# A change to a kernel

A Trainium2 kernel in raw Bass. Each change is traced through the code before it is run; then its result is given, and at the end why.

## The inputs

From the reference program:

~~~python
D_MODEL = 1024
BATCH = 1
SEQ = 512
DEPTH = 2
GRID_W = 64
CTX_LEN = 256
HEAD_DIM = 64
ROPE_BASE = 10000.0
EPS = 1e-6
NEG = -1e30
A_Q_HEADS = D_MODEL // (2 * HEAD_DIM)
A_KV_HEADS = 2
WINDOW = 128
BLOCK = 128
B_DV = 128
B_DK = 64
B_HEADS = D_MODEL // (2 * B_DV)
GATE_RANK = 16
GATE_TAU = 16.0
GLA_CHUNK = 64
C_HEADS = D_MODEL // HEAD_DIM
NA_ROWS = 8
NA_COLS = 16
NA_QCOLS = 16
NA_KCOLS = 32
D_FF = -(-8 * D_MODEL // (3 * 256)) * 256
A_Q = A_Q_HEADS * HEAD_DIM
A_KV = A_KV_HEADS * HEAD_DIM
B_QK = B_HEADS * B_DK
B_V = B_HEADS * B_DV
AB_SIZES = (A_Q, A_KV, A_KV, B_QK, B_QK, B_V, B_V, GATE_RANK, GATE_RANK)
AB_SPLITS = [int(s) for s in np.cumsum(AB_SIZES)[:-1]]
AB_IN = int(sum(AB_SIZES))
AB_OUT = A_Q + B_V
N_EVEN = (DEPTH + 1) // 2
N_ODD = DEPTH // 2
kernel_name = "hybrid_window_gla_natten_dit_block"
_drawn_inputs = setup_inputs
def setup_inputs(seed: int = 0) -> dict:
    key = jax.random.key(seed)
    ks = jax.random.split(key, 24)
    f32 = jnp.float32
    nrm = lambda k, shape, fan_in: jax.random.normal(k, shape, f32) * fan_in ** -0.5
    gain = lambda k, shape: 1.0 + 0.02 * jax.random.normal(k, shape, f32)
    return {
        "x": jax.random.normal(ks[0], (BATCH, SEQ, D_MODEL), f32),
        "c": jax.random.normal(ks[1], (BATCH, D_MODEL), f32),
        "ctx": jax.random.normal(ks[2], (BATCH, CTX_LEN, D_MODEL), f32),
        "c_ctx": jax.random.normal(ks[3], (D_MODEL,), f32),
        "w_mod": 0.5 * nrm(ks[4], (DEPTH, D_MODEL, 6 * D_MODEL), D_MODEL),
        "b_mod": 0.02 * jax.random.normal(ks[5], (DEPTH, 6 * D_MODEL), f32),
        "g_mix_pre": gain(ks[6], (DEPTH, D_MODEL)),
        "g_mix_post": gain(ks[7], (DEPTH, D_MODEL)),
        "g_ffn_pre": gain(ks[8], (DEPTH, D_MODEL)),
        "g_ffn_post": gain(ks[9], (DEPTH, D_MODEL)),
        "w_ffn_in": nrm(ks[10], (DEPTH, D_MODEL, 2 * D_FF), D_MODEL),
        "w_ffn_out": nrm(ks[11], (DEPTH, D_FF, D_MODEL), D_FF),
        "ab_w_in": nrm(ks[12], (N_EVEN, D_MODEL, AB_IN), D_MODEL),
        "ab_w_out": nrm(ks[13], (N_EVEN, AB_OUT, D_MODEL), AB_OUT),
        "a_sink": jax.random.normal(ks[14], (N_EVEN, A_Q_HEADS), f32),
        "gla_gate_f_w": nrm(ks[15], (N_EVEN, GATE_RANK, B_QK), GATE_RANK),
        "gla_gate_f_b": 0.1 * jax.random.normal(ks[16], (N_EVEN, B_QK), f32),
        "gla_gate_b_w": nrm(ks[17], (N_EVEN, GATE_RANK, B_QK), GATE_RANK),
        "gla_gate_b_b": 0.1 * jax.random.normal(ks[18], (N_EVEN, B_QK), f32),
        "gla_norm_g": gain(ks[19], (N_EVEN, B_V)),
        "na_w_in": nrm(ks[20], (N_ODD, D_MODEL, 3 * D_MODEL), D_MODEL),
        "na_w_out": nrm(ks[21], (N_ODD, D_MODEL, D_MODEL), D_MODEL),
        "na_rel_bias": 0.1 * jax.random.normal(ks[22], (N_ODD, C_HEADS, 2 * NA_ROWS - 1, 2 * NA_COLS - 1), f32),
    }
def setup_inputs(seed=0):
    import zlib
    import numpy as np
    out = dict(_drawn_inputs(seed))
    spreads = {}
    factors = {'g_mix_pre': 4.401,
     'g_mix_post': 7.03,
     'g_ffn_pre': 5.18,
     'g_ffn_post': 7.042,
     'a_sink': 64.0,
     'gla_gate_f_b': 5.285,
     'gla_gate_b_b': 6.475,
     'gla_norm_g': 8.0,
     'na_rel_bias': 8.0}
    for name, (base, spread) in spreads.items():
        noise = np.random.default_rng([zlib.crc32(name.encode()), seed]).standard_normal(out[name].shape)
        drawn = base * np.exp(spread * noise) if base else spread * noise
        out[name] = __import__('jax').numpy.asarray(drawn.astype(out[name].dtype))
    for name, factor in factors.items():
        out[name] = (out[name] * factor).astype(out[name].dtype)
    return out
~~~

## The kernel

This version passes the check below. Parts that the changes do not touch are left out, as marked.

~~~python
from contextlib import ExitStack
import numpy as np
import concourse.bass as bass
from concourse import mybir
F32, F32R, BF16 = mybir.dt.float32, mybir.dt.float32r, mybir.dt.bfloat16
ALU, ACT = mybir.AluOpType, mybir.ActivationFunctionType
AX = mybir.AxisListType.X
P = 128
D = 1024
KT = D // P
SEQ, CTX = 512, 256
LT, CT = SEQ // P, CTX // P
NT = LT + CT
TOK = SEQ + CTX
DFF = 2816
FT = DFF // P
FH = FT // 2
# ... lines 18 to 36 left out
VR = AKV + 2 * RANK
def near_runs(t):
    return {0: [(0, 4)], LT - 1: [(2 * t, 2), (2 * t - 2, 2)]}.get(t, [(2 * t, 3), (2 * t - 1, 1)])
def constants():
# ... lines 41 to 53 left out
    col = lambda i: 8 * (i // 64) + i % 8
# ... lines 55 to 64 left out
def weight_units(a):
# ... lines 66 to 73 left out
    def ffn_in(name, l, js):
        begin(name)
        for j in js:
            fm(a["w_ffn_in"][l], [(0, j * P, P)])
            fm(a["w_ffn_in"][l], [(0, DFF + j * P, P)])
    def rows(name, w, ks):
# ... lines 80 to 103 left out
    ffn_in("fi0C", 0, range(FT))
    rows("fo0C", a["w_ffn_out"][0], range(FT))
# ... lines 106 to 110 left out
    for k in range(KT):
        tm(w, k, [(0, 2 * D, D)])
    begin("v1C")
    for k in range(KT):
        tm(w, k, [(0, 2 * D, D)])
    rows("out1L", a["na_w_out"][0], range(KT))
    for half in range(2):
        ffn_in(("fi1L", half), 1, range(FH * half, FH * half + FH))
        rows(("fo1L", half), a["w_ffn_out"][1], range(FH * half, FH * half + FH))
# ... lines 120 to 122 left out
def projection_steps():
    rows = {(0, 0): 3, (0, 1): 3, (1, 0): 2, (1, 1): 2, (2, 0): 2, (2, 1): 2, (3, 0): 2}
    steps, m = {}, 3 * KT
    for at, n in rows.items():
        steps.setdefault(at, []).append(("rows", list(range(m, m + n))))
# ... lines 128 to 142 left out
def modulation_plan(start):
    hooks, before = {}, {}
    def spread(phase, at, first, last, unit_of, lead):
        todo = list(range(first, last))
# ... lines 147 to 152 left out
    half = [start["fi0L", h] for h in range(2)]
    spread(("fi0L", 0), range(3, 11), 5 * KT, 8 * KT, lambda j: half[0] + 2 * j, 5)
    spread(("fi0L", 1), range(1, 9), 8 * KT, 11 * KT, lambda j: half[1] + 2 * j, 5)
# ... lines 156 to 181 left out
def build(nc, a, out):
# ... lines 183 to 194 left out
    for name, n in (("fi0C", 2 * FT), ("fo0C", FT), ("v1C", KT)):
# ... lines 196 to 198 left out
    with ExitStack() as ctx:
        def sb(name, shape, dt=F32, scope=ctx):
            return scope.enter_context(nc.sbuf_tensor(name, shape, dt))
        x_res = sb("x_res", [P, NT, D])
# ... lines 203 to 208 left out
            state = sb("state", [P, 11, 4, P], scope=early)
        with ExitStack() as early:
            sb("before", [P, D], scope=early)
            rel = sb("rel", [P, 2, 8, BIAS_RUN], scope=early)
            on1 = sb("on1", [P, 2 * P], scope=early)
# ... lines 214 to 219 stand in the diff
        junk = sb("junk", [P, D], BF16)
        ident = sb("ident", [P, P])
        near_b = sb("near_b", [P, LT, 2 * P], BF16)
        window_b = sb("window_b", [P, 7 * P], BF16)
        tri = sb("tri", [P, 2, P])
# ... lines 225 to 229 left out
        gate_col = sb("gate_col", [P, 4, 2, KT])
# ... lines 231 to 246 left out
        with ExitStack() as s1:
# ... lines 248 to 264 left out
            with ExitStack() as s2:
                sb("fence1", [P, D], scope=s2)
# ... lines 267 to 274 left out
        with ExitStack() as s1:
            hid_hi = sb("hid_hi", [P, FH * SEQ], F32R, scope=s1)
            hid_lo = sb("hid_lo", [P, FH * SEQ], F32R, scope=s1)
            y_half = sb("y_half", [P, LT, D], scope=s1)
# ... lines 279 to 282 left out
        with ExitStack() as s1:
            c_q = sb("c_q", [P, KT, SEQ], scope=s1)
            c_k = sb("c_k", [P, KT, TOK], scope=s1)
            c_v = sb("c_v", [P, NT, D], scope=s1)
# ... lines 287 to 292 left out
        PS = ctx.enter_context(nc.psum_tensor("ps", [P, 8, 512], F32))
        def ps(bank, lo, hi, p0=0, p1=P):
            return PS[p0:p1].rearrange("p b n -> p (b n)")[:, bank * 512 + lo:bank * 512 + hi]
        def sem(name):
            return ctx.enter_context(nc.semaphore(name))
        landed = [sem(f"w_landed{i}") for i in range(RAW)]
        mod_landed = [sem(f"mod_landed{i}") for i in range(MOD_SPARE + MOD_HOLD)]
        (consts_in, par_in, x_in, gw_zero, gw_in, rel_in, stored) = map(sem, (
            "consts_in", "par_in", "x_in", "gw_zero", "gw_in", "rel_in", "stored"))
        gl_min, gl_av, r_out, r_turned, r_in, rope_in = map(sem, ("gl_min", "gl_av", "r_out", "r_turned", "r_in", "rope_in"))
        ident_in, masks_done, c_zero = sem("ident_in"), sem("masks_done"), sem("c_zero")
        w_lo_dve, mod_used, pre_half = sem("w_lo_dve"), sem("mod_used"), sem("pre_half")
# ... lines 305 to 311 stand in the diff
            "post_y", "post_ssq", "post_ms", "post_rs", "post_n", "post_x"))
        (v_act, v_dve, fe_act, fe_dve, rope_m, rope_done, bo_done, fe1_act) = map(sem, (
            "v_act", "v_dve", "fe_act", "fe_dve", "rope_m", "rope_done", "bo_done", "fe1_act"))
        (ff_silu, ff_full, ff_hi, ff_lo, half_done) = map(sem, ("ff_silu", "ff_full", "ff_hi", "ff_lo", "half_done"))
        at_b, v_mixed = sem("at_b"), sem("v_mixed")
        (at_sa, at_sb, at_r, at_m, at_p, at_ta, at_tb, at_t5, at_ea, at_eb, at_e5, at_o) = map(sem, (
            "at_sa", "at_sb", "at_r", "at_m", "at_p", "at_ta", "at_tb", "at_t5", "at_ea", "at_eb", "at_e5", "at_o"))
        (at_shift, at_sink, at_den, at_rinv, at_rr, at_rc, at_on, at_hi, at_lo) = map(sem, (
            "at_shift", "at_sink", "at_den", "at_rinv", "at_rr", "at_rc", "at_on", "at_hi", "at_lo"))
        (gl_z, gl_abs, gl_exp, gl_ln, gl_la, gl_cum, gl_eq, gl_ek, gl_dec, gl_q, gl_k, gl_kt, gl_ktc) = map(sem, (
            "gl_z", "gl_abs", "gl_exp", "gl_ln", "gl_la", "gl_cum", "gl_eq", "gl_ek", "gl_dec", "gl_q", "gl_k",
            "gl_kt", "gl_ktc"))
        (gl_ds, gl_u, gl_s, gl_att, gl_msk, gl_o, gl_ssq, gl_ms, gl_rs, gl_on, gl_f, gl_full, gl_hi, gl_lo) = map(
            sem, ("gl_ds", "gl_u", "gl_s", "gl_att", "gl_msk", "gl_o", "gl_ssq", "gl_ms", "gl_rs", "gl_on", "gl_f",
                  "gl_full", "gl_hi", "gl_lo"))
        TM = [("v0", 6), ("out0L", 4), ("out0C", 2), (("fo0L", 0), 4), (("fo0L", 1), 4), ("fo0C", 2), ("v1L", 4),
              ("v1C", 2), ("out1L", 4), (("fo1L", 0), 4), (("fo1L", 1), 4)]
# ... lines 329 to 332 left out
        PRE = {"mix0": 0, "ffn0L": 6, "ffn0C": 10, "mix1": 12, "ffn1L": 18}
        POST = {"out0L": 0, "out0C": 4, "fo0L": 6, "fo0C": 10, "out1L": 12, "fo1L": 16}
        FI = {("fi0L", 0): 0, ("fi0L", 1): FH, "fi0C": 2 * FH, ("fi1L", 0): 4 * FH, ("fi1L", 1): 5 * FH}
# ... lines 336 to 357 left out
        def mod_place(m):
# ... lines 359 to 361 left out
            return mod_early[:, n, :] if n < MOD_RING else \
                (gate_b[:, 1, :], xs[:, 0, :], xs[:, 1, :], full[:].rearrange("p k n -> p (k n)"))[n - MOD_RING]
# ... lines 364 to 368 left out
        def mod_load(eng, m):
# ... lines 370 to 373 left out
            eng.dma_start(mod_place(m), a["w_mod"][l, k * P:(k + 1) * P, i * D:(i + 1) * D])\
# ... lines 375 to 377 left out
        for phase in (("fi0L", 0), ("fi0L", 1), "fi0C"):
# ... lines 379 to 383 left out
        def in0_rows(i, half):
            return [m for name, x in in0_steps.get((i, half), ()) if name == "rows" for m in x]
        def row_place(b):
            if b in (3, 4):
                return att_m[:, b % 2, 0:256]
            return gate_b[:, b % 2, 0:256] if b < 3 else mod_row[:, b % 2, :]
# ... lines 390 to 400 left out
        def bcast(ap, n):
            return bass.AP(ap.tensor, ap.offset, [list(x) for x in ap.ap] + [[0, n]])
# ... lines 403 to 417 left out
                return (dst.rearrange("p (b r c) -> p r b c", b=8, c=8), src.rearrange("p (r b c) -> p r b c", b=8, c=8))
            return dst, src
        def rel_load(g, part=0):
            b, r = divmod(part, 8)
            p = 64 * b + 8 * r
# ... lines 423 to 430 stand in the diff
                     "fo0C": (pre_lo, PRE["mix1"] + LT)}
        def post_place(name, i):
            return x_res[:, LT + i % 2, :] if name in ("out1L", "fo1L") else full[:].rearrange("p k n -> p (k n)")
        def post_add(eng, name, i, t):
            eng.wait_ge(post_n, POST[name] + i + 1)
            eng.tensor_tensor(x_res[:, t, :], x_res[:, t, :], post_place(name, i), ALU.add).then_inc(post_x, 1)
        posts_before = {"mix0": 0, "ffn0L": 4, "ffn0C": 6, "ffn1L": 0}
        PRE_MOD = {"mix0": (0, 0), "ffn0L": (3, 1), "ffn0C": (3, 1), "mix1": (6, 2), "ffn1L": (9, 3)}
        def pre_bank(name, n):
            if name == "ffn1L":
                return 2 * (n - PRE[name])
            return {"mix0": 2, "ffn0L": 0}.get(name, 4) + 2 * (n % 2)
        def tm_bank(name, i):
            return {"out0L": (4, 6, 0, 2), "out0C": (4, 6), "v1C": (4, 6)}.get(name, (0, 2, 4, 6))[i]
        def free_full(eng, name, i):
# ... lines 446 to 450 left out
            if name == "ffn1L":
# ... lines 452 to 464 left out
        def _(sync):
            sync.dma_start(ident[:], a["k_ident"]).then_inc(ident_in, 16)
# ... lines 467 to 516 left out
            for t in L_TILES:
                sync.wait_ge(post_x, POST["fo1L"] + t + 1)
# ... lines 519 to 521 left out
        def _(pool):
# ... lines 523 to 536 left out
            def pre(name, i):
                n = PRE[name] + i
                root(ssq_pre[:, n:n + 1], ms_pre[:, n:n + 1], rs_pre[:, n:n + 1], D, n, pre_ssq, pre_ms, pre_rs)
# ... lines 540 to 548 left out
            pool.wait_ge(w_used, sp("out0L"))
# ... lines 550 to 557 left out
            for i in range(LT):
                post("out0L", i)
                if i == 2:
                    pre("ffn0L", 0)
                    feed(sp("out0C") + 1)
            feed(sp("out0C") + 2)
            for i in range(1, LT):
                pre("ffn0L", i)
                feed(sp("out0C") + i + 2)
            feed(sp(("fi0L", 0)) + RING - 1)
            for i in range(CT):
                post("out0C", i)
# ... lines 570 to 572 left out
            for j in range(LT + 1):
                if j < LT:
                    post("fo0L", j)
                    post_add(pool, "fo0L", j, j)
# ... lines 577 to 579 left out
            for i in range(CT):
                post("fo0C", i)
# ... lines 582 to 587 left out
            for p, (t, g, f) in enumerate(PAIRS[1]):
                if p % 2 == 0 and 0 < p <= 2 * RING:
                    feed(sp("out1L") + p // 2 - 1)
                if p == 0:
                    pool.wait_ge(rel_in, 16 * 32)
                for x in range(2):
# ... lines 594 to 596 left out
                    for first, n in near_runs(t):
                        top = BIAS_RUN - 1 - 8 * (first - 2 * t + 2)
                        run = rel[:, g, 7 - (2 * f + x), top:top + 1]
                        run = bass.AP(run.tensor, run.offset, [list(run.ap[0]), [-8, n], [-BIAS_ROW, 8], [-1, 8]])
# ... lines 601 to 604 left out
                if p < 4:
# ... lines 606 to 608 left out
                    u, rows = (2, 0, 3, 1)[p], slice(0, 64) if p % 2 == 0 else slice(64, P)
                    pool.wait_ge(at_b, 2 * (p + 1))
                    pool.tensor_copy(v_mix[rows, p // 2, :], c_v[rows, u, :]).then_inc(v_mixed, 1)
                    pool.wait_ge(v_mixed, p + 1)
            feed(sp("out1L") + 7)
            for i in range(LT):
                post("out1L", i)
                if i:
                    pre("ffn1L", i - 1)
            feed(sp(("fi1L", 0)))
            pre("ffn1L", LT - 1)
            feed(sp(("fi1L", 0)) + 1)
            feed(sp(("fo1L", 1)) + FH - 1)
            for i in range(LT):
                post("fo1L", i)
        @block.scalar
        def _(act):
# ... lines 626 to 632 left out
            def feed(s):
                while fed[0] <= min(s, n_units - 1):
# ... lines 635 to 639 left out
                    act.activation(w_hi[:, u % RING, 0:width], w_raw[:, u % RAW, 0:width],
                                   ACT.Copy).then_inc(w_hi_done, 1)
                    fed[0] += 1
            def mod_copy(b):
                act.wait_ge(mod_used, KT * (b + 1))
                if b >= 2:
                    act.wait_ge(mod_turned, b - 1)
                act.activation(row_place(b), ps(mod_bank(b), 0, 256), ACT.Copy).then_inc(mod_copied, 1)
# ... lines 648 to 651 left out
            def pre_high(name, i, tiles):
                n, t = PRE[name] + i, tiles[i]
                lc, (b, j) = int(t >= LT), PRE_MOD[name]
                act.wait_ge(pre_tr, n + 1)
                free_full(act, name, i)
                act.wait_ge(mod_der, 2 * j + 1)
                act.wait_ge(mod_done, b + 1)
                for k in range(KT // 2):
                    last = act.activation(*turned(name, t, k, n), ACT.Identity, bias=mod_col[:, b, lc, k:k + 1], scale=pre_a[:, j, lc, k:k + 1])
# ... lines 661 to 663 left out
                act.activation(tile_of(h_hi, name, t), full_tile(name, t), ACT.Copy).then_inc(pre_hi, 1)
            def post_square(name, i, k_units=None):
                n = POST[name] + i
                if k_units is None:
                    act.wait_ge(post_y, n_y[name] + i + 1)
                    src = y_half[:, i, :]
                else:
# ... lines 671 to 682 stand in the diff
                    f = f0 + j
                    feed(s + 2 * j + RING - 1)
                    act.wait_ge(w_used, s + 2 * j + 1)
                    if f >= 2:
                        act.wait_ge(ff_full, f - 1)
                    act.activation(silu_g[:, f % 2, 0:width], ps(2 * (f % 2), 0, width), ACT.Silu)\
                        .then_inc(ff_silu, 1)
                    feed(s + 2 * j + RING)
                    act.wait_ge(ff_full, f + 1)
                    act.activation(hid_hi[:, j * width:(j + 1) * width], hid_f[:, f % 2, 0:width], ACT.Copy)\
                        .then_inc(ff_hi, 1)
                    feed(s + 2 * j + RING + 1)
                    if hooks and j in hooks:
                        hooks[j]()
                    for m in mod_next.get((name, j), ()):
                        mod_load(act, m)
            def attention(layer, meanwhile):
                pairs, q0, c0 = PAIRS[layer], PAIR0[layer], CHUNK0[layer]
                prob = (prob0, prob1)[layer]
                def evacuate(p):
# ... lines 703 to 706 left out
                    act.activation(turned_probs(layer, p)[:, 0, 0:m], ps(4, 0, m), ACT.Copy).then_inc(at_ea, 1)
                    if s_cols(layer, p) > m:
                        act.wait_ge(at_t5, fifths(layer, p))
                        act.activation(turned_probs(layer, p)[:, :, m:m + P],
                                       ps(4, 0, 2 * P).rearrange("p (x n) -> p x n", x=2), ACT.Copy).then_inc(at_e5, 1)
# ... lines 712 to 719 left out
                def inverse_rows(c):
# ... lines 721 to 723 left out
                    act.activation(mixed_out(layer), ps(6 + (c0 + c) % 2, 2 * P, 4 * P), ACT.Copy).then_inc(at_rc, 1)
                def high(c):
# ... lines 726 to 728 left out
                    if layer == 0:
                        act.activation(h_hi[:, f:f + 2, t * P:(t + 1) * P], src, ACT.Copy).then_inc(at_hi, 1)
                        return
                    for i in range(2):
                        dst, order = group_out(layer, t, g, f + i)
                        last = act.activation(dst(h_hi), order(src[:, i]), ACT.Copy)
# ... lines 735 to 764 left out
            mod_copy(0)
            mod_copy(1)
# ... lines 767 to 771 left out
            for t in range(NT):
                wait_tm(act, "v0", t, KT)
                act.activation(b_v[:, t, :], ps(t, 0, BV), ACT.Copy).then_inc(v_act, 1)
            mod_copy(2)
            def in0_unit(i):
                act.wait_ge(w_used, sp("in0") + i + 1)
                lat, con = ps(2 * (i % 2), 0, SEQ), ps(2 * (i % 2) + 1, 0, CTX)
                if i >= 8:
                    dst = a_k if i == 8 else a_q[:, i - 9]
                    act.activation(dst[:, SEQ:], con, ACT.Copy).then_inc(fe_act, 1)
                    return
                if i < 2:
                    dst, fn, scale = b_k[:, i], ACT.Copy, 1.0
                    if i == 0:
                        act.wait_ge(masks_done, 1)
                elif i < 4:
                    dst, fn, scale = b_q[:, i - 2], ACT.Copy, SCALE
# ... lines 789 to 798 left out
            def gla_square(t):
                act.wait_ge(gl_o, t + 1)
# ... lines 801 to 803 left out
            for i in range(13):
                feed(sp("in0") + i + 2)
                if i == 1:
# ... lines 807 to 812 left out
                    mod_copy(3)
# ... lines 814 to 817 left out
                if i == 3:
                    mod_copy(4)
# ... lines 820 to 823 left out
                in0_unit(i)
                if i == 1:
                    gla_decay(0)
                    gla_decay(1)
                if i == 2:
# ... lines 829 to 836 stand in the diff
                if i == 2:
                    feed(sp("out0C") + 1)
                    pre_square("ffn0L", 0, L_TILES, (post_x, POST["out0L"] + 1))
            feed(sp("out0C") + 2)
            for i in range(1, LT):
                pre_square("ffn0L", i, L_TILES, (post_x, POST["out0L"] + i + 1))
                feed(sp("out0C") + i + 2)
            for i in range(LT):
                pre_high("ffn0L", i, L_TILES)
                feed(sp("out0C") + i + 6)
            feed(sp(("fi0L", 0)) + RING - 1)
            for i in range(CT):
                post_square("out0C", i, KT)
            for i in range(CT):
# ... lines 851 to 859 stand in the diff
                                      pre_square("mix1", i - 1, L_TILES, (post_x, POST["fo0L"] + i)) if i else None))
                     for j in range(LT + 1)}
# ... lines 862 to 867 stand in the diff
            for i in range(CT):
                pre_square("mix1", LT + i, range(NT), (post_x, POST["fo0C"] + i + 1))
            feed(sp("qk1") + RING - 1)
            for i in range(16):
                s = sp("qk1") + i
# ... lines 873 to 877 left out
                if KT <= i < KT + 4:
                    for part in range(8 * (i - KT), 8 * (i - KT) + 8):
                        act.dma_start(*rel_load(part // 16, part % 16)).then_inc(rel_in, 16)
                if i < KT:
                    act.activation(c_q[:, i, :], ps(bank, 0, SEQ), ACT.Copy, scale=SCALE).then_inc(fe1_act, 1)
# ... lines 883 to 892 stand in the diff
                    act.activation(c_v[:, t, :], ps(tm_bank(name, i), 0, D), ACT.Copy).then_inc(v_act, 1)
                feed(sp(name) + KT + RING - 1)
            feed(sp("v1C") + 1)
            layer1_values("v1L", L_TILES)
            feed(sp("v1C") + 7)
            attention(1, lambda: layer1_values("v1C", C_TILES))
            feed(sp("out1L") + 7)
            for i in range(LT):
                post_square("out1L", i, KT)
                if i:
                    pre_square("ffn1L", i - 1, L_TILES, (post_x, POST["out1L"] + i))
            pre_high("ffn1L", 0, L_TILES)
            feed(sp(("fi1L", 0)))
            pre_square("ffn1L", 3, L_TILES, (post_x, POST["out1L"] + 4))
            pre_high("ffn1L", 1, L_TILES)
# ... lines 908 to 914 stand in the diff
            for i in range(LT):
                post_square("fo1L", i)
        @block.vector
        def _(dve):
            def pre_scale(name, i, tiles):
# ... lines 920 to 925 left out
            def pre_modulate(name, i, tiles):
                n, lc, (b, j) = PRE[name] + i, int(tiles[i] >= LT), PRE_MOD[name]
                dve.wait_ge(pre_tr, n + 1)
                free_full(dve, name, i)
                dve.wait_ge(mod_der, 2 * j + 1)
                dve.wait_ge(mod_done, b + 1)
                for k in range(KT // 2, KT):
                    last = dve.tensor_scalar(*turned(name, tiles[i], k, n), pre_a[:, j, lc, k:k + 1], mod_col[:, b, lc, k:k + 1], ALU.mult, ALU.add)
# ... lines 934 to 943 left out
                    pre_modulate(name, i, tiles)
                    if 2 <= i + 2 < len(tiles):
                        pre_scale(name, i + 2, tiles)
                    pre_low(name, i, tiles)
            def post_norm(name, i, t, k_units=None):
# ... lines 949 to 955 stand in the diff
                    dve.wait_ge(*full_free[name])
                dve.scalar_tensor_tensor(post_place(name, i), src, rs_post[:, n:n + 1], gate_b[:, lc, :], ALU.mult,
                                         ALU.mult).then_inc(post_n, 1)
                if name != "fo0L":
                    post_add(dve, name, i, t)
            def take_half(name, k_units):
                for i in range(LT):
                    wait_tm(dve, name, i, k_units)
                    dve.tensor_copy(y_half[:, i, :], ps(2 * i, 0, D)).then_inc(half_done, 1)
            def add_half(name, short, i, k_units):
                wait_tm(dve, name, i, k_units)
                dve.wait_ge(half_done, LT * (1 + (short == "fo1L")))
                dve.tensor_tensor(y_half[:, i, :], y_half[:, i, :], ps(2 * i, 0, D), ALU.add).then_inc(post_y, 1)
            def modulation(b):
# ... lines 970 to 972 left out
                bias = bass.AP(bias.tensor, bias.offset, [list(bias.ap[0]), [0, 2], [1, KT]])
                rows = ps(column_bank(b), 0, 256).rearrange("p (j g v) -> p v g j", j=2, g=4)[:, 0:2]
                dve.tensor_tensor(mod_col[:, b].rearrange("p v (g j) -> p v g j", j=2), rows,
# ... lines 976 to 981 left out
                gain = bass.AP(gain.tensor, gain.offset, [list(gain.ap[0]), [0, 2], [1, KT]])
                dve.wait_ge(mod_done, b + 1)
                if i in (1, 4):
                    dve.scalar_tensor_tensor(pre_a[:, 2 * l + which], mod_col[:, b], 1.0, gain, ALU.add,
                                             ALU.mult).then_inc(mod_der, 1)
                else:
                    dve.tensor_tensor(gate_col[:, 2 * l + which], mod_col[:, b], gain, ALU.mult).then_inc(mod_der, 1)
# ... lines 989 to 994 left out
            def ffn_in(name, n_js, width, hooks=None):
                s, f0 = sp(name), FI[name]
                for j in range(n_js):
                    f = f0 + j
                    dve.wait_ge(w_used, s + 2 * j + 2)
                    dve.wait_ge(ff_silu, f + 1)
                    if f >= 2:
                        dve.wait_ge(ff_lo, f - 1)
                    dve.tensor_tensor(hid_f[:, f % 2, 0:width], silu_g[:, f % 2, 0:width],
                                      ps(2 * (f % 2) + 1, 0, width), ALU.mult).then_inc(ff_full, 1)
                    if by_dve[s]:
                        feed(s + 2 * j + 1 + RING)
                    dve.wait_ge(ff_hi, f + 1)
                    dve.tensor_tensor(hid_lo[:, j * width:(j + 1) * width], hid_f[:, f % 2, 0:width],
                                      hid_hi[:, j * width:(j + 1) * width].bitcast(F32), ALU.subtract)\
                        .then_inc(ff_lo, 1)
                    if hooks and j in hooks:
                        hooks[j]()
                    if by_dve[s]:
                        feed(s + 2 * j + 2 + RING)
            def attention(layer):
# ... lines 1016 to 1050 left out
                def shift(c):
# ... lines 1052 to 1054 left out
                    heads = bass.AP(heads.tensor, heads.offset, [list(heads.ap[0]), [1, 2], [4, 2]])
# ... lines 1056 to 1119 left out
            rows = [ps(6 + b, 0, 3 * VR).rearrange("p (t n) -> p t n", t=3) for b in range(2)]
            for b in range(2):
                dve.tensor_copy(r_tok[:, 3 * b:3 * b + 3, :], rows[b][:, :, AKV:VR]).then_inc(r_out, 1)
            for b in range(2):
                dve.tensor_copy(a_v[:, 3 * b:3 * b + 3, :], rows[b][:, :, 0:AKV]).then_inc(v_dve, 1)
# ... lines 1125 to 1301 left out
            for i in range(LT):
                add_half(("fo1L", 1), "fo1L", i, FH)
                if i:
                    post_norm("fo1L", i - 1, i - 1)
            post_norm("fo1L", LT - 1, LT - 1)
        @block.tensor
        def _(pe):
            readers = {}
            def claim(*banks):
                for b in banks:
                    for s, v in readers.pop(b, ()):
                        pe.wait_ge(s, v)
            def read_by(banks, *who):
                for b in banks:
                    readers[b] = who
# ... lines 1317 to 1381 left out
            def modulation_rows(todo):
                for m in todo:
                    b, k = divmod(m, KT)
                    bank = mod_bank(b)
                    if k == 0:
                        claim(bank)
# ... lines 1388 to 1393 left out
                    if k == KT - 1:
                        read_by((bank,), (mod_copied, b + 1))
            def modulation_columns(b):
                bank = column_bank(b)
                claim(bank)
                pe.wait_ge(mod_copied, b + 1)
                for j in range(2):
                    mm = pe.transpose(ps(bank, j * P, (j + 1) * P), row_place(b)[:, j * P:(j + 1) * P], ident[:])
                mm.then_inc(mod_turned, 1)
                read_by((bank,), (mod_done, b + 1))
            def pre_turn(name, tiles):
                for i in tiles:
                    n = PRE[name] + i
                    b = pre_bank(name, n)
                    claim(b, b + 1)
                    pe.wait_ge(pre_xs, n + 1)
                    for k in range(KT):
# ... lines 1411 to 1427 stand in the diff
                    f = f0 + j
                    if j == 0 and halves:
                        for half in range(2):
                            pe.wait_ge(pre_lo, PRE[halves] + (half + 1) * LT // 2)
                            for up in range(2):
                                bank = 2 * (f % 2) + up
                                if half == 0:
                                    claim(bank)
                                at, n = half * width // 2, width // 2
                                fm_unit(s + up, [(ps(bank, at, at + n), col0 + at, n)], half == 1)
                                read_by((bank,), (ff_full, f + 1) if up else (ff_silu, f + 1))
                        continue
                    for up in range(2):
                        bank = 2 * (f % 2) + up
                        claim(bank)
                        fm_unit(s + 2 * j + up, [(ps(bank, 0, width), col0, width)])
                        read_by((bank,), (ff_full, f + 1) if up else (ff_silu, f + 1))
                    if hooks and j in hooks:
                        hooks[j]()
                    modulation_rows(mod_hooks.get((name, j), ()))
# ... lines 1448 to 1453 left out
            def attention(layer, start):
                pairs, q0, c0 = PAIRS[layer], PAIR0[layer], CHUNK0[layer]
                prob = (prob0, prob1)[layer]
                def scores(p):
# ... lines 1458 to 1460 left out
                    claim(*banks[0], *banks[1])
                    runs = [key_runs(layer, t, x) for x in range(2)]
                    for i in range(len(runs[0])):
                        for x in range(2):
                            rows = slice(64 * x, 64 * x + 64)
                            if layer == 0:
                                q, kk = a_q[rows, f, t * P:(t + 1) * P], a_k[rows]
                            else:
                                q, kk = c_q[rows, 4 * g + f, t * P:(t + 1) * P], c_k[rows, 4 * g + f]
                            at, col, width = runs[x][i]
                            mm = pe.matmul(ps(scores_bank(layer, p, x), at, at + width), q, kk[:, col:col + width],
# ... lines 1472 to 1474 left out
                    for x in range(2):
                        read_by(banks[x], (at_r, 2 * (q0 + p) + x + 1))
# ... lines 1477 to 1482 left out
                def turns(p):
                    n = s_cols(layer, p) // P
                    for x in range(2):
                        pe.wait_ge(at_p, 2 * (q0 + p) + x + 1)
                        claim(4 + x)
                        for j in range(min(n, 4)):
                            mm = pe.transpose(ps(4 + x, j * P, (j + 1) * P), probs(p, x, j), ident[:])
                        (mm.then_inc(at_ta, 1) if x == 0 else mm.then_inc(at_tb, 1))
                    read_by((4,), (at_ea, q0 + p + 1))
                    read_by((5,), (at_eb, q0 + p + 1))
                    if n > 4:
                        claim(4)
                        for x in range(2):
                            mm = pe.transpose(ps(4, x * P, (x + 1) * P), probs(p, x, 4), ident[:])
                        mm.then_inc(at_t5, 1)
                        read_by((4,), (at_e5, fifths(layer, p)))
# ... lines 1499 to 1507 left out
                def values(p):
                    t, g, f = pairs[p]
                    bank, at = 6 + (c0 + p // 2) % 2, P * (p % 2)
                    if p % 2 == 0:
                        claim(bank)
# ... lines 1513 to 1526 left out
                def norms(c):
                    bank = 6 + (c0 + c) % 2
                    pe.wait_ge(at_rinv, c0 + c + 1)
                    for i in range(2):
                        for x in range(2):
                            r = sm[:, (c0 + c) % 2, 3, 2 * i + x:2 * i + x + 1]
                            mm = pe.matmul(ps(bank, (2 + i) * P, (3 + i) * P, 64 * x, 64 * x + 64),
                                           bass.AP(r.tensor, r.offset, [list(r.ap[0]), [0, 64]]), ident[:],
# ... lines 1535 to 1552 left out
            pe.transpose(ps(6, 0, 96), par_rows[0:96, 0, :], ident[0:96, 0:96]).then_inc(par_turned, 1)
            pe.transpose(ps(7, 0, 84), par_rows[0:84, 1, :], ident[0:84, 0:84]).then_inc(par_turned, 1)
# ... lines 1555 to 1570 left out
            for t in range(NT):
                read_by((t,), (v_act, t + 1))
            read_by((6, 7), (v_dve, 2))
            pe.wait_ge(r_out, 2)
            claim(2, 6)
            for t in range(NT):
                mm = pe.matmul(ps(*(6, t * P, (t + 1) * P) if t < LT else (2, (t - LT) * P, (t - LT + 1) * P), 0, 32),
                               r_tok[:, t, :], ident[:], start=True, stop=True)
            mm.then_inc(r_turned, 1)
            read_by((2, 6), (r_in, 1))
            modulation_rows(range(2 * KT, 3 * KT))
            def gla_z(n):
                bank, t = 4 + n % 2, GLA_TILES[n]
                claim(bank)
# ... lines 1585 to 1588 left out
                read_by((bank,), (gl_abs, n + 1))
            def gla_cum(n):
                bank = (4, 5, 4, 5, 6, 4)[n]
                claim(bank)
# ... lines 1593 to 1597 left out
                read_by((bank,), (gl_ek, n + 1))
            def gla_keys(n):
                bank, t = (5, 6, 4, 5, 6, 4)[n], GLA_TILES[n]
                claim(bank)
                pe.wait_ge(gl_k, n + 1)
                for m in range(4):
                    mm = pe.transpose(ps(bank, m * P, (m + 1) * P), kg[:, m, t * P:(t + 1) * P], ident[:])
                mm.then_inc(gl_kt, 1)
                read_by((bank,), (gl_ktc, n + 1))
            def gla_change(i):
                claim(4 + i % 2, 6 + i % 2)
                if i == 0:
                    pe.wait_ge(gl_ktc, NT)
                for hh in range(2):
                    for m in range(4):
                        bank = 4 + 2 * (m // 2) + i % 2
                        chunk = (f_order, b_order)[m // 2][i]
                        t, rows = chunk // 2, slice(64 * (chunk % 2), 64 * (chunk % 2) + 64)
                        head = 2 * (m % 2) + hh
                        mm = pe.matmul(ps(bank, (m % 2) * P, (m % 2 + 1) * P, 64 * hh, 64 * hh + 64),
                                       kg_t[rows, t, m * P + 64 * hh:m * P + 64 * hh + 64],
                                       b_v[rows, t, head * P:(head + 1) * P], start=True, stop=True)
                mm.then_inc(gl_ds, 1)
                read_by((4 + i % 2, 6 + i % 2), (gl_u, i + 1))
            def gla_scores(t):
                claim(4, 5)
# ... lines 1624 to 1626 left out
                for d in range(2):
                    for h in range(4):
                        m, rows = 2 * d + h // 2, slice(64 * (h % 2), 64 * (h % 2) + 64)
                        mm = pe.matmul(ps(4 + h % 2, (2 * d + h // 2) * P, (2 * d + h // 2 + 1) * P), kg[rows, m, cols],
                                       qg[rows, m, cols], start=True, stop=True)
                mm.then_inc(gl_att, 1)
                read_by((4, 5), (gl_msk, t + 1))
            def gla_out(t):
                claim(6, 7)
# ... lines 1636 to 1644 left out
                for d in range(2):
                    for half in range(2):
                        chunk = 2 * t + half
                        i = (f_order, b_order)[d].index(chunk)
                        for h in range(4) if i else ():
                            m, rows = 2 * d + h // 2, slice(64 * (h % 2), 64 * (h % 2) + 64)
                            mm = pe.matmul(ps(6 + h % 2, (h // 2) * P, (h // 2 + 1) * P, 64 * half, 64 * half + 64),
                                           qg[rows, m, chunk * CH:(chunk + 1) * CH], state[rows, i - 1, m, :],
                                           start=False, stop=d == 1, skip_group_check=True)
                mm.then_inc(gl_o, 1)
                read_by((6, 7), (gl_on, t + 1))
            def gla_turn(t):
                pe.wait_ge(gl_on, t + 1)
                claim(4)
                for h in range(4):
                    mm = pe.transpose(ps(4, h * P, (h + 1) * P), gla_on[:, t % 2, h * P:(h + 1) * P], ident[:])
                mm.then_inc(gl_f, 1)
                read_by((4,), (gl_full, t + 1))
            gla = {"z": gla_z, "cum": gla_cum, "kt": gla_keys, "ds": gla_change, "scores": gla_scores, "out": gla_out,
                   "turn": gla_turn, "rows": modulation_rows, "columns": modulation_columns}
# ... lines 1665 to 1669 left out
            for i in range(13):
                bl = 2 * (i % 2)
                claim(bl, bl + 1)
                fm_unit(sp("in0") + i, [(ps(bl, 0, SEQ), 0, SEQ), (ps(bl + 1, 0, CTX), SEQ, CTX)],
                        middle=lambda: in0_step(i, 0))
                read_by((bl, bl + 1), (fe_act, i + 1), *([(fe_dve, i - 7)] if i >= 8 else []))
# ... lines 1676 to 1682 stand in the diff
            tm_product("out0L", KT, h_act, L_TILES, two_halves("out0L"), tail=2)
            for i in range(LT):
                b = tm_bank("out0L", i)
                read_by((b, b + 1), (post_n, POST["out0L"] + i + 1))
            tm_product("out0C", KT, h_act, C_TILES, two_halves("out0C"), before=lambda i: claim(4 + 2 * i, 5 + 2 * i),
                       after=lambda k: pre_turn("ffn0L", [OUT0_TURNS[k]]) if k in OUT0_TURNS else None)
            for i in range(CT):
                read_by((4 + 2 * i, 5 + 2 * i), (post_n, POST["out0C"] + i + 1))
            ffn_in(("fi0L", 0), FH, 0, SEQ, {1: lambda: pre_turn("ffn0C", range(CT)),
                                             6: lambda: modulation_columns(5), 9: lambda: modulation_columns(6)},
                   "ffn0L")
            claim(*range(8))
# ... lines 1695 to 1701 stand in the diff
            ffn_out(("fo0L", 1), ("fi0L", 1), FH, L_TILES, SEQ, 0, tail=2)
            for i in range(LT):
                read_by((2 * i, 2 * i + 1), (post_y, i + 1))
            hooks = {6: lambda: modulation_columns(11)}
            hooks |= {7 + 2 * i: (lambda i=i: pre_turn("mix1", [i])) for i in range(LT)}
            ffn_in("fi0C", FT, SEQ, CTX, hooks)
            claim(0, 1, 2, 3)
            ffn_out("fo0C", "fi0C", FT, C_TILES, CTX, LT)
            for i in range(CT):
                read_by((2 * i, 2 * i + 1), (post_n, POST["fo0C"] + i + 1))
            pe.wait_ge(pre_lo, PRE["mix1"] + LT)
            for i in range(16):
                bank = qk_bank(i)
                if i < KT:
                    claim(bank)
                    outs = [(ps(bank, 0, SEQ), 0, SEQ)]
                else:
                    claim(bank, bank + 1)
                    pe.wait_ge(pre_lo, PRE["mix1"] + NT)
                    outs = [(ps(bank, 0, SEQ), 0, SEQ), (ps(bank + 1, 0, CTX), SEQ, CTX)]
                fm_unit(sp("qk1") + i, outs)
# ... lines 1723 to 1729 stand in the diff
                read_by((2 * i, 2 * i + 1), (v_act, NT + i + 1))
            pe.wait_ge(fe1_act, 16)
            def context_values(first_scores):
                claim(4, 5, 6, 7)
                tm_product("v1C", KT, h_act, C_TILES, two_halves("v1C"),
                           after=lambda k: first_scores() if k == 5 else None)
                for i in range(CT):
                    read_by((4 + 2 * i, 5 + 2 * i), (v_act, NT + LT + i + 1))
            attention(1, context_values)
            claim(*range(8))
            pe.wait_ge(at_lo, ALL_CHUNKS)
            for i in range(LT):
                read_by((2 * i, 2 * i + 1), (post_n, POST["out1L"] + i + 1))
# ... lines 1743 to 1749 stand in the diff
                read_by((2 * i, 2 * i + 1), (half_done, LT + i + 1))
            ffn_in(("fi1L", 1), FH, 0, SEQ)
            claim(*range(8))
            ffn_out(("fo1L", 1), ("fi1L", 1), FH, L_TILES, SEQ, 0, tail=RING)
INPUTS = ["x", "c", "ctx", "c_ctx", "w_mod", "b_mod", "g_mix_pre", "g_mix_post", "g_ffn_pre", "g_ffn_post", "w_ffn_in",
          "w_ffn_out", "ab_w_in", "ab_w_out", "a_sink", "gla_gate_f_w", "gla_gate_f_b", "gla_gate_b_w",
          "gla_gate_b_b", "gla_norm_g", "na_w_in", "na_w_out"]
def kernel(**inputs):
# ... lines 1758 to 1763 left out
    handles = {name: nc.dram_tensor(f"in_{name}", v.shape, mybir.dt.from_np(v.dtype), kind="ExternalInput").ap()
               for name, v in arrays.items()}
    out = nc.dram_tensor("out_y", (1, SEQ, D), F32, kind="ExternalOutput").ap()
# ... lines 1767 to 1769 left out
~~~

## The check

Each version is built for the chip and then run in the instruction-level simulator with its race detector on. The run must end, and the outputs must be finite and agree with the reference within bounds. A version can fail by a data race, a semaphore race, a deadlock, NaN or inf, wrong values, a read of memory that it has not written, or a refusal by the build. The simulator fills memory that was never written with NaN and refuses most reads of bytes that still belong to an earlier tile. The race detector takes semaphore waits and drains, with what follows from them, as order. Queue order serves between TensorE's matmuls and transposes, except in the row-tile case below; on another engine it does not order a compute instruction's write after an earlier compute instruction's read, whatever the distance. It also counts as data races, when nothing orders them, two engines on one PSUM bank and 32-partition quadrant, reads included; two matmuls from different row tiles of one tiling mode into one bank and quadrant; and two Pool instructions in which different Q7 cores both read or both write the same 16 partitions, the cores being counted from each operand's start partition. A wait on an engine's compute instruction covers its earlier compute instructions. Most reads of SBUF or PSUM bytes last written under another tensor's name are refused, padding included.

## Change 1, to the kernel above

~~~diff
--- before.py
+++ after.py
@@ -214,6 +214,7 @@
         with ExitStack() as early:
             sb("before_r", [P, 5 * D], scope=early)
             r_tok = sb("r_tok", [P, NT, 2 * RANK], scope=early)
+        gate_rows = nc.dram_tensor("gate_rows", (4, 2, D), F32).ap()
         gate_b = sb("gate_b", [P, 2, D])
         xs = sb("xs", [P, 2, D])
         full = sb("full", [P, KT, P])
@@ -305,7 +306,7 @@
         (w_hi_done, w_lo_done, w_used, tm_done) = map(sem, ("w_hi_done", "w_lo_done", "w_used", "tm_done"))
         (small_done, par_turned, par_done, c_done) = map(sem, ("small_done", "par_turned", "par_done", "c_done"))
         (mod_copied, mod_turned, mod_done, mod_der) = map(sem, ("mod_copied", "mod_turned", "mod_done", "mod_der"))
-        (gb_ready, gb_done) = map(sem, ("gb_ready", "gb_done"))
+        (gate_out, gate_in) = map(sem, ("gate_out", "gate_in"))
         (pre_ssq, pre_ms, pre_rs, pre_xs, pre_tr, pre_full, pre_hi, pre_lo) = map(sem, (
             "pre_ssq", "pre_ms", "pre_rs", "pre_xs", "pre_tr", "pre_full", "pre_hi", "pre_lo"))
         (post_y, post_ssq, post_ms, post_rs, post_n, post_x) = map(sem, (
@@ -423,8 +424,8 @@
             first = BIAS_PAD + (8 * g + 7) * BIAS_HEAD + (7 - r) * BIAS_ROW - 1 - 8 * b
             first = 2 * BIAS_PAD + 16 * BIAS_HEAD - 1 - (first + BIAS_RUN - 1)
             return rel[p:p + 8, g], bass.AP(a["rel_rev"].tensor, first, [[1, 8], [BIAS_HEAD, 8], [1, BIAS_RUN]])
-        gb_base, gb_after = [0, 2, 4, 5], [0, 6, 12, 16]
-        gb_need = {"out0L": (1, 2), "out0C": (1, 2), "fo0L": (3, 4), "fo0C": (3, 4), "out1L": (5, 5), "fo1L": (6, 6)}
+        gb_after = [0, 6, 12, 16]
+        gb_need = {"out0L": 1, "out0C": 1, "fo0L": 2, "fo0C": 2, "out1L": 3, "fo1L": 4}
         tm_name = {"out0L": "out0L", "out0C": "out0C", "fo0C": "fo0C", "out1L": "out1L"}
         n_y = {"fo0L": 0, "fo1L": LT}
         full_free = {"out0L": (at_lo, CHUNK0[1]), "out0C": (pre_lo, PRE["ffn0C"]), "fo0L": (pre_lo, PRE["mix1"]),
@@ -671,12 +672,19 @@
                     wait_tm(act, tm_name[name], i, k_units)
                     src = ps(tm_bank(name, i), 0, D)
                 square(src, ssq_post[:, n:n + 1], post_ssq, n + 1)
-            def gate_rows(b, n_lc):
-                for lc in range(n_lc):
-                    act.wait_ge(gb_ready, gb_base[b] + lc + 1)
-                    if gb_after[b]:
-                        act.wait_ge(post_n, gb_after[b])
-                    act.activation(gate_b[:, lc, :], ps(4 + 2 * lc, 0, D), ACT.Copy).then_inc(gb_done, 1)
+            def gate_store(j):
+                act.wait_ge(mod_der, 2 * j + 2)
+                act.dma_start(gate_rows[j].rearrange("v (k p) -> p v k", p=P), gate_col[:, j],
+                              allow_slow_non_contiguous=True).then_inc(gate_out, 16)
+            def gate_load(j):
+                act.wait_ge(gate_out, (16, 32, 64, 64)[j])
+                if gb_after[j]:
+                    act.wait_ge(post_n, gb_after[j])
+                else:
+                    act.wait_ge(gl_o, NT)
+                rows = gate_rows[j]
+                act.dma_start(gate_b[:], bass.AP(rows.tensor, rows.offset, [[0, P], [D, 2], [1, D]]))\
+                    .then_inc(gate_in, 16)
             def ffn_in(name, n_js, width, hooks=None):
                 s, f0 = sp(name), FI[name]
                 for j in range(n_js):
@@ -829,8 +837,10 @@
                     gla_decay(5)
                 for m in in0_later.get((i, 1), ()):
                     mod_load(act, m)
+                if i == 4:
+                    gate_store(0)
+            gate_load(0)
             attention(0, lambda: None)
-            gate_rows(0, 2)
             feed(sp("out0C"))
             for i in range(LT):
                 post_square("out0L", i, KT)
@@ -851,9 +861,9 @@
                 pre_square("ffn0C", i, C_TILES, (post_x, POST["out0C"] + i + 1))
             ffn_in(("fi0L", 0), FH, SEQ,
                    {1: lambda: [pre_high("ffn0C", i, C_TILES) for i in range(CT)], 5: lambda: mod_copy(5),
-                    8: lambda: mod_copy(6), 10: lambda: mod_copy(7)})
+                    8: lambda: [mod_copy(6), gate_store(1)], 10: lambda: [mod_copy(7), gate_load(1)]})
             feed(sp(("fi0L", 1)) + RING - 1)
-            ffn_in(("fi0L", 1), FH, SEQ, {0: lambda: gate_rows(1, 2), 4: lambda: mod_copy(8), 7: lambda: mod_copy(9),
+            ffn_in(("fi0L", 1), FH, SEQ, {4: lambda: mod_copy(8), 7: lambda: mod_copy(9),
                                           9: lambda: mod_copy(10)})
             feed(sp("fi0C") + RING - 1)
             hooks = {j: (lambda i=j: (post_square("fo0L", i) if i < LT else None,
@@ -862,6 +872,8 @@
             hooks |= {8 + 2 * j: (lambda i=j: pre_high("mix1", i, L_TILES)) for j in range(LT)}
             hooks[5] = lambda: mod_copy(11)
             ffn_in("fi0C", FT, CTX, hooks)
+            gate_store(2)
+            gate_store(3)
             feed(sp("qk1") + 1)
             for i in range(CT):
                 post_square("fo0C", i, FT)
@@ -883,10 +895,11 @@
                     if i == 4:
                         for t in C_TILES:
                             pre_high("mix1", t, range(NT))
+                    if i == 6:
+                        gate_load(2)
                 else:
                     act.activation(c_k[:, i - KT, 0:SEQ], ps(bank, 0, SEQ), ACT.Copy)
                     act.activation(c_k[:, i - KT, SEQ:], ps(bank + 1, 0, CTX), ACT.Copy).then_inc(fe1_act, 1)
-            gate_rows(2, 1)
             def layer1_values(name, tiles):
                 for i, t in enumerate(tiles):
                     wait_tm(act, name, i, KT)
@@ -908,7 +921,7 @@
             feed(sp(("fi1L", 0)) + 1)
             pre_high("ffn1L", 2, L_TILES)
             pre_high("ffn1L", 3, L_TILES)
-            ffn_in(("fi1L", 0), FH, SEQ, {4: lambda: gate_rows(3, 1)})
+            ffn_in(("fi1L", 0), FH, SEQ, {4: lambda: gate_load(3)})
             feed(sp(("fi1L", 1)) + RING - 1)
             ffn_in(("fi1L", 1), FH, SEQ)
             feed(sp(("fo1L", 1)) + FH - 1)
@@ -949,7 +962,7 @@
                 n, lc = POST[name] + i, int(t >= LT)
                 src = ps(tm_bank(name, i), 0, D) if k_units else y_half[:, i, :]
                 dve.wait_ge(post_rs, n + 1)
-                dve.wait_ge(gb_done, gb_need[name][lc])
+                dve.wait_ge(gate_in, 16 * gb_need[name])
                 if n:
                     dve.wait_ge(post_x, n)
                 if name in full_free:
@@ -1411,17 +1424,6 @@
                         mm = pe.transpose(ps(b, k * P, (k + 1) * P), xs[:, n % 2, k * P:(k + 1) * P], ident[:])
                     mm.then_inc(pre_tr, 1)
                     read_by((b, b + 1), (pre_full, n + 1), (pre_half, n + 1))
-            def gate_rows(j, n_lc):
-                pe.wait_ge(mod_der, 2 * j + 2)
-                for lc in range(n_lc):
-                    claim(4 + 2 * lc, 5 + 2 * lc)
-                    for k in range(KT):
-                        col = gate_col[:, j, lc, k:k + 1]
-                        mm = pe.matmul(ps(4 + 2 * lc, k * P, (k + 1) * P),
-                                       bass.AP(col.tensor, col.offset, [list(col.ap[0]), [0, P]]), ident[:],
-                                       start=True, stop=True)
-                    mm.then_inc(gb_ready, 1)
-                    read_by((4 + 2 * lc, 5 + 2 * lc), (gb_done, gb_base[j] + lc + 1))
             def ffn_in(name, n_js, col0, width, hooks=None, halves=None):
                 s, f0 = sp(name), FI[name]
                 for j in range(n_js):
@@ -1676,7 +1678,6 @@
                 in0_step(i, 1)
             pe.wait_ge(rope_done, 5)
             attention(0, lambda first: first())
-            gate_rows(0, 2)
             claim(*range(8))
             pe.wait_ge(gl_lo, NT)
             pe.wait_ge(at_lo, CHUNK0[1])
@@ -1695,7 +1696,7 @@
             ffn_out(("fo0L", 0), ("fi0L", 0), FH, L_TILES, SEQ, 0, tail=2)
             for i in range(LT):
                 read_by((2 * i, 2 * i + 1), (half_done, i + 1))
-            ffn_in(("fi0L", 1), FH, 0, SEQ, {0: lambda: gate_rows(1, 2), 1: lambda: modulation_columns(7),
+            ffn_in(("fi0L", 1), FH, 0, SEQ, {1: lambda: modulation_columns(7),
                                              5: lambda: modulation_columns(8), 8: lambda: modulation_columns(9),
                                              10: lambda: modulation_columns(10)})
             claim(*range(8))
@@ -1723,7 +1724,6 @@
                 read_by((bank,) if i < KT else (bank, bank + 1), (fe1_act, i + 1))
                 if i == 3:
                     pre_turn("mix1", C_TILES)
-            gate_rows(2, 1)
             claim(*range(8))
             tm_product("v1L", KT, h_act, L_TILES, two_halves("v1L"), tail=2)
             for i in range(LT):
@@ -1743,7 +1743,7 @@
             tm_product("out1L", KT, h_act, L_TILES, two_halves("out1L"), tail=RING,
                        between=lambda i, k: pre_turn("ffn1L", [0]) if (i, k) == (LT - 1, KT - RING) else None)
             pre_turn("ffn1L", range(1, LT))
-            ffn_in(("fi1L", 0), FH, 0, SEQ, {4: lambda: gate_rows(3, 1)}, "ffn1L")
+            ffn_in(("fi1L", 0), FH, 0, SEQ, None, "ffn1L")
             claim(*range(8))
             ffn_out(("fo1L", 0), ("fi1L", 0), FH, L_TILES, SEQ, 0, tail=2)
             for i in range(LT):
~~~

### Trace

1. The hunks, in order.
 - Adds DRAM tensor `gate_rows` of shape (4, 2, D).
 - Replaces semaphores `gb_ready`, `gb_done` by `gate_out`, `gate_in`.
 - Drops `gb_base`; `gb_need` becomes a count per name.
 - ScalarE: `gate_rows(b, n_lc)` becomes `gate_store(j)` (DMA `gate_col` to DRAM) and `gate_load(j)` (broadcast DMA into `gate_b`).
 - `gate_store(0)` at in0 i == 4; `gate_load(0)` before attention(0).
 - fi0L half 0: `gate_store(1)` at hook 8, `gate_load(1)` at hook 10; the half 1 hook 0 goes.
 - `gate_store(2)`, `gate_store(3)` after fi0C; `gate_load(2)` at qk1 i == 6; `gate_load(3)` at fi1L half 0 hook 4.
 - VectorE `post_norm` waits `gate_in`.
 - TensorE `gate_rows` and its four calls go, with their claims of banks 4 to 7.

2. Names and addresses. Both local functions called `gate_rows` are deleted and every printed call goes, so inside ScalarE's functions the name means the DRAM AP. The store's destination `rearrange("v (k p) -> p v k", p=P)` has steps [1,128], [1024,2], [128,8], against source `gate_col[:, j]` of [128, 2, 8]. Element (p, v, k) lands at v*1024 + k*128 + p. The old matmul put `gate_col[:, j, lc, k]` into columns k*128 to k*128+127, the same channel order. The load's source starts at j*2048 with [[0,128],[1024,2],[1,1024]], so each partition gets both rows, the shape of `gate_b[:]`. Channel order agrees.

3. Are the DMAs legal? Both are plain fp32 copies issued from ScalarE, which the Trainium skill's DMA page lists as a hardware-descriptor issuer. The store's last dim lowers to one descriptor per element: 2048 in all, 128 per engine over 16 engines, far below the 65,535 limit; the code passes `allow_slow_non_contiguous=True`. Repeats are on the load's source, not its destination. No PSUM operand is involved.

4. Are the stored bytes written? `mod_der` rises once per b in 1, 2, 4, 5, 7, 8, 10, 11, so b = 2, 5, 8, 11 give values 2, 4, 6, 8. `gate_store(j)` waits for 2j+2, which matches `gate_col[:, 2*l+which]` for j = 0..3. The gain AP has a zero step over 2, so both v rows are written, also for layer 1, where the old code turned only one. Each j has its own slot, so nothing rewrites it under the DMA.

5. `gate_out` values. ScalarE issues store 0, load 0 (wait 16), store 1, load 1 (wait 32), stores 2 and 3, load 2 (wait 64), load 3 (wait 64). Could store 1's partial counts meet the wait for 16? Store 1 is issued after that wait has passed. Stores 2 and 3 overlap in flight, yet no wait asks for 48; 64 needs all the increments of both. So every DRAM read follows a full landing.

6. `gate_in` values. Load 0 brings 16; `post_norm` for out0L and out0C waits 16. Load 1 waits `post_n` >= 6, which lies after VectorE's last wait for 16. Load 2 waits 12 (fo0L is 6..9, fo0C 10..11), load 3 waits 16. Only one load is therefore outstanding, and no wait can be met by a mixture.

7. `gate_b`, write after read, loads 1 to 3. Its readers after load 0 are the `scalar_tensor_tensor` instructions, each incrementing `post_n`. The waits 6, 12 and 16 are taken by ScalarE before it issues the DMA and cover all earlier readers. Load 1 now lands in fi0L half 0 rather than at half 1 hook 0. Does something use `gate_b` in between? The printed `mod_place` list puts `gate_b[:, 1, :]` beside `xs` and `full`, which are busy during layer 0; `row_place` takes `gate_b` only for b < 3. That closes it apart from the omitted branch of `mod_place`.

8. `gate_b`, load 0. Earlier users under that name are `mod_copy(0..2)` (ScalarE writes), their TensorE transposes, and a modulation weight slot read by `modulation_rows`. The new wait is `gl_o` >= NT, an increment of the last `gla_out`. The rows for b = 3 and 4 end at in0 step (3, 0): 3+3+2+2+2+2+2 = 16 chunks. `gla_out(5)` needs the chunk states, scores and earlier norms. The Trainium skill's TensorE page says matmuls complete in program order, so this increment covers those reads; the weight DMA and ScalarE's copies were already waited for by TensorE. The exact step of each `out` is in omitted lines, but a call after the projections' early steps is what `gl_ktc` >= NT in `gla_change` implies.

9. Does load 0 hang? ScalarE stops after its 13 in0 units and before attention(0). TensorE's GLA steps are called by `in0_step` inside its own 13 trips, ahead of attention(0). They need ScalarE's `fe_act`, decays and squares, issued in the loop just finished; attention(0) has `lambda: None` as its side work. No backward edge from attention(0) appears.

10. Do the stores hang? Store 0 at i == 4 follows `mod_copy(4)` at i == 3, which waits `mod_turned` >= 3, hence columns(2) are turned; `modulation(2)` on VectorE remains. Store 1 at hook 8 follows `mod_copy(5)` at 5 and TensorE columns(5) at 6. VectorE's hook must be at 8 or earlier: at hook 8 it needs only `ff_hi` of j = 8, which ScalarE issues before its own hook, while a hook at 9 would wait on ScalarE's j = 9. Those hook numbers are left out. Stores 2 and 3 follow the whole of fi0C, with columns(11) at TensorE hook 6 and 22 trips available. The printed rhythm of one step per engine fits, and no printed line contradicts it.

11. Do the load waits hang? At fi0L hook 10, `post_n` >= 6 is already needed by `pre_square("ffn0C", 1)` through `post_x`. At qk1 i == 6, `post_n` >= 12 precedes `pre_high` of the context tiles at i == 4. At fi1L hook 4, `post_n` >= 16 precedes `pre_square("ffn1L", 3)`. All are satisfied earlier in ScalarE's own order.

12. Removed TensorE blocks. Their claims popped readers of banks 4 to 7. After attention(0), after qk1 and after fi1L half 0 a `claim(*range(8))` follows. In fi0L half 1 the `half_done` entries stay in `readers` until `modulation_rows` or `modulation_columns` claims its bank, or the final claim. Products use banks 0 to 3 with their own claims. The `mod_der` wait on TensorE guarded only the deleted matmuls.

13. Weighing. The riskiest new access is load 0's DMA over `gate_b`, closed by `gl_o` >= NT with TensorE's ordered completion; the loads after it close by `post_n`. The residual doubt is VectorE's hook position for store 1. The forecast is a run that ends with matching values.

Verdict before the run: it passes the check (chance of passing: 80 in 100).

### Result

The version failed with a data race.

~~~text
RaceCondition: Single-core race (core 0)
WRITE(rel) without proper synchronization with prior op WRITE(gate_b) that updates gate_in to 48, but this WRITE only waited on gate_in >= 32. Both are SDMA packets (numbered per (queue, engine) ring, over the whole run, in the order their producers registered them): prior is packets on HWDGE queue of Activation (qActDynamicHW) engines 0,1,2,3,4,5,6,7,8,9,10,11,12,13,14,15 (#65 on engine 0); current is packets on HWDGE queue of Activation (qActDynamicHW) engines 0,1,2,3,4,5,6,7 (#66 on engine 0): the two DMAs spray these bytes over their engines differently (or the simulator does not know whic [cut]
Prior Instruction I-3635 : ACT DMACopy wait:S[post_n]>=12 out=[dt.float32@gate_b_set:[[2048, 128], [1, 2048]]] in=[dt.float32@gate_rows_set+4096:[[0, 128], [1, 2048]]] queue=qActDynamicHW mode=Copy oob_is_err=True cce_op=AluOpType.bypass single_packet=False ant_dge_precooked=True  update:S[gate_in]+=16
Current Instruction I-3646 : ACT DMACopy wait:S[pre_lo]>=18 out=[dt.float32@rel_set:[[4240, 8], [265, 8], [1, 265]]] in=[dt.float32@in_rel_rev_set+3720:[[1, 8], [465, 8], [1, 265]]] queue=qActDynamicHW mode=Copy oob_is_err=True cce_op=AluOpType.bypass single_packet=False ant_dge_precooked=True  update:S[rel_in]+=16
~~~

## Trying a fix

The prior write I-3635 is `gate_load(2)`: it waits `post_n` 12, reads `gate_rows` from +4096 = 2 * 2048, fills 2048 floats and lifts `gate_in` to 48. The current write I-3646 is a `rel_load`, waiting `pre_lo` 18, with only `gate_in` 32 known. The scopes opened as `early` close before `gate_b` is allocated. `before` spans floats 0 to 1023; `rel` has 2 * 8 * 265 = 4240, spanning 1024 to 5263. `gate_b[:, 1]` is 1024 to 2047, inside `rel`. The old `gate_rows(2, 1)` wrote row 0 alone; the changed load's `[D, 2]` and `gate_b[:]` also write row 1. Layer 1 posts only latent tiles, so `lc` is 0. The load must cover one row for j = 2 and, by the same slip, j = 3. A wait would only order an unneeded write.

~~~diff
--- before.py
+++ after.py
@@ -684,5 +684,6 @@
                     act.wait_ge(gl_o, NT)
                 rows = gate_rows[j]
-                act.dma_start(gate_b[:], bass.AP(rows.tensor, rows.offset, [[0, P], [D, 2], [1, D]]))\
+                n_lc = 2 if j < 2 else 1
+                act.dma_start(gate_b[:, 0:n_lc, :], bass.AP(rows.tensor, rows.offset, [[0, P], [D, n_lc], [1, D]]))\
                     .then_inc(gate_in, 16)
             def ffn_in(name, n_js, width, hooks=None):
~~~

Loads 2 and 3 then touch floats 0 to 1023 only, which `rel` does not cover, and every layer 1 `post_norm` reads that row. Each DMA still adds 16, so the waits for 48 and 64 stand; loads 0 and 1 keep both rows. Load 3 still waits `post_n` 16. The remaining risk is a second fault after the stopping point, in attention of layer 1 or around load 3, but the printed waits cover both loads. Chance of passing: 90 in 100.

The patched version passed the check.

The run confirms the cause and the patch: with loads 2 and 3 cut to row 0 the check passes, though the patched version was not run on a chip. It cures the fault, adds no order and gives up only a row that layer 1 never uses. Load 3's cut was not tested alone, so its need is not proven. `gate_store(2)` and `gate_store(3)` still store a second row that nothing now reads, which is harmless.

## Why change 1 failed

One queue does not order two DMAs' writes: a later write is not ordered after an earlier write within one ring, and nothing is ordered across engines. The message shows that these two also run on different sets of engines, and the Trainium skill's DMA page gives the rule: wait for the first DMA's full completion count before issuing the second; the same queue or engine is not a substitute. Before the change, `gate_rows(2, 1)` kept off the shared bytes.

On a chip, late gate values could overwrite the bias in `rel`; the one whole trip between them (i == 7) gives the load time to land, but nothing makes the `rel_load` wait for it (not run).

The trace in hindsight. Step 7 went wrong. It took `gate_b`'s users to be those that use its name, asked "Does something use `gate_b` in between?" for load 1 only, and closed loads 2 and 3 by the `post_n` waits. Those waits cover readers of `gate_b`, not a later writer of the same bytes under another name.

Step 1 listed `gate_load(2)` at i == 6, and step 2 saw that a load fills both rows of `gate_b`, but no step asked what lies under the row that `gate_rows(2, 1)` had left alone. Step 4 saw that row 1 was new for layer 1, yet checked only that its source was written.

The printed `rel_load` loop at `KT <= i < KT + 4` stands just behind load 2 on ScalarE, with no `gate_in` wait in between.

Step 13 repeated the error, saying that the loads after load 0 close by `post_n`, and consequently ranked load 0 as the riskiest access. Step 8 leaned on omitted lines for where `gla_out` runs; the patched version keeps that wait.

To carry over. When a write becomes a DMA or its extent grows, compute which tensors of other scopes share its bytes. Check that their earlier uses are ordered before it, and that every later read or write of those bytes is ordered after its completion, for a DMA through a wait for the full count of its semaphore.
